# A change to a kernel

A Trainium2 kernel in raw Bass. Each change is traced through the code before it is run; then its result is given, and at the end why.

## The inputs

From the reference program:

~~~python
D_MODEL = 1024
BATCH = 1
SEQ = 512
DEPTH = 1
D_MIX = D_MODEL
A_WIDTH = D_MIX // 4
A_GROUPS = 4
A_GROUP_DIM = A_WIDTH // A_GROUPS
A_CHUNK = 128
B_WIDTH = D_MIX // 4
B_EXPAND = 64
B_HEADS = B_WIDTH // B_EXPAND
B_KDIM = B_EXPAND
B_VDIM = B_WIDTH // B_HEADS
B_FDIM = B_HEADS * B_KDIM
B_CHUNK = 128
C_WIDTH = D_MIX - A_WIDTH - B_WIDTH
C_HEAD_DIM = 64
C_HEADS = C_WIDTH // C_HEAD_DIM
C_BLOCK = 128
COL_WIDTHS = (A_WIDTH, A_WIDTH, A_WIDTH,
              B_FDIM, B_FDIM, B_WIDTH, B_WIDTH,
              C_WIDTH, C_WIDTH, C_WIDTH, C_WIDTH, C_HEADS)
D_IN = 3 * A_WIDTH + 2 * B_FDIM + 2 * B_WIDTH + 4 * C_WIDTH + C_HEADS
NORM_EPS = 1e-6
F_FLOOR = 1e-30
DEPTH_2 = 2
GRID_W = 64
BLOCK_Q = 128
EPS = 1e-6
N_BRANCH = 4
A_HEADS = 4
A_DH = 128
A_WIDTH_2 = A_HEADS * A_DH
A_CONV = 3
B_HEADS_2 = 8
B_KV = 2
B_DH = 64
B_WIDTH_2 = B_HEADS_2 * B_DH
ROPE_THETA = 10000.0
C_HEADS_2 = 8
C_DH = 64
C_WIDTH_2 = C_HEADS_2 * C_DH
C_WIN_R = 8
C_WIN_C = 16
D_HEADS = 4
def setup_inputs(seed=0):
    out = dict(first_inputs(seed))
    for name, value in second_inputs(seed + 1).items():
        if name != "x":
            out[name + "_2"] = value
    return out
def setup_inputs(seed=0):
    import zlib
    import numpy as np
    out = dict(_drawn_inputs(seed))
    spreads = {}
    factors = {'gmlp_ln_g': 8.0,
     'gmlp_ln_b': 8.0,
     'gmlp_b_s': 2.868,
     'hgrn_onorm_g': 3.458,
     'a_norm_g_2': 6.76,
     'b_qnorm_g_2': 8.0,
     'b_knorm_g_2': 8.0,
     'c_rpb_2': 51.767,
     'd_lambda_k1_2': 3.116,
     'd_subln_g_2': 4.403,
     'norm2_g_2': 2.961,
     'final_g_2': 8.186}
    for name, (base, spread) in spreads.items():
        noise = np.random.default_rng([zlib.crc32(name.encode()), seed]).standard_normal(out[name].shape)
        drawn = base * np.exp(spread * noise) if base else spread * noise
        out[name] = jnp.asarray(drawn.astype(out[name].dtype))
    for name, factor in factors.items():
        out[name] = (out[name] * factor).astype(out[name].dtype)
    return out
~~~

## The kernel

This version passes the check below. Parts that the changes do not touch are left out, as marked.

~~~python
from contextlib import ExitStack
import numpy as np
import concourse.bass as bass
from concourse import mybir
F32 = mybir.dt.float32
F32R = mybir.dt.float32r
BF16 = mybir.dt.bfloat16
U32 = mybir.dt.uint32
ACT = mybir.ActivationFunctionType
ALU = mybir.AluOpType
AX = mybir.AxisListType.X
P = 128
SEQ = 512
NT = SEQ // P
# ... lines 15 to 18 left out
BIG = 1e30
# ... lines 20 to 22 left out
DH = 64
SCALE = DH ** -0.5
# ... lines 25 to 45 left out
GATE_ROWS = 36
SPLIT_ROWS = 64 + GATE_ROWS
GATE_BANK = 5
class Block:
    def __init__(self, name, weight, row0, kchunks, col0, cols, orient, src="h", gates=False, order=None, by_tile=False, bank0=0,
                 beside=None):
        self.name, self.weight, self.row0, self.kchunks = name, weight, row0, kchunks
        self.col0, self.cols, self.orient, self.src, self.gates = col0, cols, orient, src, gates
# ... lines 54 to 88 left out
        for half in range(2):
            out[f"G{b}{half}"] = Block(f"G{b}{half}", w, 0, KD, COL2["GL"] + 1024 * b + 512 * half, 512, "feat")
            out[f"U{b}{half}"] = Block(f"U{b}{half}", f"w_up_{'abcd'[b]}_2:{l}", 0, 4, 512 * half, 512, "feat", "y")
    for half in range(2):
        out[f"O{half}"] = Block(f"O{half}", f"w_out_2:{l}", 0, KD, 512 * half, 512, "tok", by_tile=half == 1)
# ... lines 94 to 97 left out
        for half in range(2):
            out[f"FD{f}{half}"] = Block(f"FD{f}{half}", f"w_ffn_down_2:{l}", FFN_COL0[f], n // P, 512 * half,
                                        512, "tok", "y", by_tile=half == 1 and f == len(FFN_COLS) - 1)
# ... lines 101 to 137 left out
class Count:
# ... lines 139 to 143 left out
    def at(self, name):
        return self.seen.get(name, 0)
# ... lines 146 to 154 left out
def by_column(z):
    return z.rearrange("p (r c) -> p c r", c=GRID_C)
def column_rows(z):
    return z.rearrange("p (c r) -> p c r", r=GRID_R)
def diff_items():
    return [dict(kind="diff", h=h, t=t, comp=c, kmax=SEQ, head=h, q=((4 * c + h) // 2, h % 2),
# ... lines 161 to 163 left out
    return [(it["q"], it["k"]) for it in items[::NT]]
def keeps_k(items, g):
    rows = row_groups(items)
# ... lines 167 to 172 stand in the diff
    return [y0 + sum(weighs(it) for it in items[:s]) for s in range(len(items))]
def first_slot(it):
    return NT * (it["h"] % 2) + it["t"]
# ... lines 176 to 184 left out
def scan_step(s):
    h, j, back = s // 8, s % 8 // 2, s % 2
    lo, hi = (0, (j + 1) * P) if back else (j * P, SEQ)
# ... lines 188 to 202 left out
def build(nc, a, out):
# ... lines 204 to 209 left out
    with ctx:
# ... lines 211 to 216 left out
        yH = sb("yH", [P, 4, SEQ], F32R)
        yL = sb("yL", [P, 4, SEQ], F32R)
# ... lines 219 to 224 left out
        ytok = sb("ytok", [P, NT, SEQ])
        tab = sb("tab", [P, BIAS0 + 2 * BIAS_W])
        sbufS = sb("sbufS", [P, 3, SEQ])
        sbufPT = sb("sbufPT", [P, 2, SEQ])
# ... lines 229 to 237 left out
        at = [0]
# ... lines 239 to 261 left out
        lsum = cols(8)
        lsum0 = cols(2 * NT)
        rs = cols(4)
# ... lines 265 to 309 left out
        bank = [ctx.enter_context(nc.psum_tensor(f"bank{i}", [P, SEQ], F32)) for i in range(8)]
        SC, TP, PV = 4, 6, 7
# ... lines 312 to 326 left out
        names = """
            x_tile0 x_tile1 x_tile2 x_tile3 ident_norm consts masks_ready landed0 landed1 landed2 w_hi w_lo groups free0 free1 free2 free3 free4 free5
            act_step dve_step gp_step
            one_set half_ready norm_sq norm_ms norm_sd rstd_ready gained_ready xn_ready xn2_ready tp_done tp_hi tp_free
            left_ready right_ready
            sc_done hi_done split_done k_low_done mx_done ex_done pt_done ptev pv_done y_done
            tab_dma0 tab_dma1 bias_dma0 bias_dma1 table_ready mask_dma v_out v_moved e_done qk_done p_done o_done hh_done
            sq_ready ms_ready sd_ready conv_done conv_tanh merged_ready merged_hi merged_lo qk_ready row_abs row_log rows_ready pad_zero logits_done rowt_done rowt_read mcol_ready
            tanh_ready ropeq_ready y_ready hid_hi hid_ready
# ... lines 336 to 342 stand in the diff
        free = [S[f"free{j}"] for j in range(GATE_BANK + 1)]
        block = ctx.enter_context(nc.Block())
        def wsrc(b, k0, kn):
            name, _, l = b.weight.partition(":")
# ... lines 347 to 350 left out
        def raw_view(u):
            b, k0, kn, _ = units[u]
            return wraw[:, u % RAW_SLOTS, 0:kn * b.cols].rearrange("p (k n) -> p k n", k=kn)
        landed_at, parts_seen = [], [0] * RAW_SLOTS
        for u, (b, _, _, _) in enumerate(units):
            parts_seen[u % RAW_SLOTS] += len(b.parts)
            landed_at.append(16 * parts_seen[u % RAW_SLOTS])
        def w_views(u):
            b, k0, kn, _ = units[u]
# ... lines 360 to 386 left out
        def _(sp):
# ... lines 388 to 390 left out
            def weight(u):
                b, k0, kn, _ = units[u]
# ... lines 393 to 413 left out
        def _(pool):
# ... lines 415 to 488 left out
        def _(pe):
# ... lines 490 to 518 left out
            def dense(l, name, fresh=0, between=None, start=0, stop=None, each=None, hidden=None,
                      by_chunk=None, gated=None):
                b = by_name[(l, name)]
                chunk = n.at("tp") - fresh + sum(kn for _, kn in b.units[:start])
                if b.by_tile:
                    stop = len(b.units) - 2
                for i, (_, kn) in list(enumerate(b.units))[start:stop]:
                    chunk += kn
                    if fresh and not (by_chunk and i == 0):
                        pe.wait_ge(S["tp_free"], chunk)
                    if gated is not None:
                        pe.wait_ge(S["merged_lo"], gated + chunk - n.at("tp"))
                    for t in range(b.banks):
                        group(b, i, t, by_chunk if (i, t) == (0, 0) else None, hidden)
                        if each and (i, t) in each:
                            each[i, t]()
                    if between:
                        between(i)
                if b.by_tile:
                    for i, t in PAIR_ORDER:
                        group(b, stop + i, t)
            def transposes(src, chunks, ready, count, each=0, halves=True, banks=None):
                if count:
                    pe.wait_ge(S[ready], n(ready, count))
                for k in chunks if isinstance(chunks, tuple) else range(chunks):
                    if each:
                        pe.wait_ge(S[ready], n(ready, each))
                    i = n("tp") - 1
                    n("tp_hi", int(halves))
                    if i >= TR_BANKS:
                        pe.wait_ge(S["tp_free"], i - TR_BANKS + 1)
                    dst = bank[banks[k] if banks else SC + i % TR_BANKS]
                    for t in range(NT):
                        mm = pe.transpose(dst[:, t * P:(t + 1) * P], src[:, t, k * P:(k + 1) * P],
                                          ident[:, :])
                    mm.then_inc(S["tp_done"], 1)
            def normed(l, name, last=None, late_right=False):
# ... lines 556 to 558 left out
                for sem, count in (("tp", KD), ("tp_hi", KD), ("xn_ready", NT), ("xn2_ready", NT)):
# ... lines 560 to 580 left out
                def last_right():
                    pe.wait_ge(S["xn2_ready"], right + NT)
                    for k in (4, 5, 6):
                        turn(k, NT - 1).then_inc(S["tp_done"], 1)
# ... lines 585 to 587 left out
                for k in (0, 1, 2, 3):
                    turn(k, NT - 1).then_inc(S["tp_done"], 1)
                if not late_right:
                    last_right()
                for t in range(b.banks):
                    if t:
                        pe.wait_ge(S["tp_free"], c0 + t + 2)
# ... lines 595 to 598 left out
                    if t == 1:
                        for tt in range(NT):
                            mm = turn(7, tt)
                        mm.then_inc(S["tp_done"], 1)
                dense(l, name, KD, start=1)
            def softmax(items, v, side):
                i0 = n("items", len(items)) - len(items)
                nth_y = y_numbers(items, n)
                kind = items[0]["kind"]
                biased = kind in ("nat", "diff")
                pe.wait_ge(S["tp_free"], n.at("tp"))
                pe.wait_ge(S["low_zero"], n("low_zero"))
                for s in range(max(len(items) + 3, len(side))):
                    if s < len(items):
                        it, i = items[s], i0 + s
                        if i >= 2:
                            pe.wait_ge(S["mx_done" if biased else "ex_done"], i - 1)
                        if s in (0, 1):
                            pe.wait_ge(S["ex_done"], i0)
                        kmax, dst = it["kmax"], bank[SC + i % 2]
                        tok = slice(it["t"] * P, (it["t"] + 1) * P)
# ... lines 620 to 624 left out
                        keys = slice(it.get("key0", 0), it.get("key0", 0) + kmax)
                        pe.matmul(dst[:, 0:kmax], q_split[slot][:, tok], k_twice[slot][:, keys], start=True, stop=False)
                        mm = pe.matmul(dst[:, 0:kmax], q_split[slot][:, tok], k_low[slot][:, keys], start=False,
                                       stop=kind != "fox")
                        if kind == "fox":
                            pe.matmul(dst[:, 0:kmax], row_sel[0:SPLIT_ROWS, it["h"]:it["h"] + 1].to_broadcast(
                                [SPLIT_ROWS, P]), row_nm[0:SPLIT_ROWS, 0:kmax], start=False, stop=True)
                            mm = pe.matmul(dst[:, kmax - P:kmax], ident16[:, :], causal16[:, :], start=False, stop=True,
                                           skip_group_check=True)
                        mm.then_inc(S["sc_done"], 1)
                    if s < len(side) and side[s]:
                        group(*side[s])
                    if 2 <= s < len(items) + 2 and weighs(items[s - 2]):
# ... lines 638 to 643 stand in the diff
                            pe.wait_ge(S["ptev"], y)
                        for c in range(it["kmax"] // P):
                            mm = pe.transpose(bank[TP][:, c * P:(c + 1) * P], sbufS[:, y % 3, c * P:(c + 1) * P],
                                              ident[:, :])
                        mm.then_inc(S["pt_done"], 1)
                    if 3 <= s < len(items) + 3 and weighs(items[s - 3]):
                        it, y = items[s - 3], nth_y[s - 3]
                        pe.wait_ge(S["ptev"], y + 1)
                        if y >= 1:
                            pe.wait_ge(S["y_done"], y)
# ... lines 654 to 661 stand in the diff
                if t in (0, 3):
                    return v1[:, c + 2 * (t // 3), :]
                return v2[:, c + t - 1, :]
            def evacuated(b):
                for j in range(b.banks):
                    pe.wait_ge(free[j], b.nth[j] + 1)
            def mlstm(l, side):
                i0 = 32 * l
                for s in range(36):
                    if s < 32:
                        i, (h, j, back, lo, hi) = i0 + s, scan_step(s)
# ... lines 673 to 682 left out
                    if s in SCAN_VALUES:
                        h, t, back = SCAN_VALUES[s]
                        nth = i0 + SCAN_ORDER.index((h, t, back))
                        pe.wait_ge(S["p_done"], i0 + (8 * (h + 1) if back else s))
# ... lines 687 to 693 left out
                        for sj in srcs:
                            mm = pe.matmul(dst[:, 0:P + 1], pmat[:, back, sj, t * P:(t + 1) * P],
                                           v1a[:, sj, h, :], start=sj == srcs[0], stop=sj == srcs[-1])
                        mm.then_inc(S["o_done"], 1)
            def hgrn_keys():
                pe.wait_ge(S["ke_ready"], 1)
                for m in range(3):
                    for g in range(2):
                        mm = pe.transpose(bank[TP + m // 2][:, (2 * (m % 2) + g) * P:(2 * (m % 2) + g + 1) * P],
                                          ke[:, g, m * P:(m + 1) * P], ident[:, :])
                    mm.then_inc(S["keT_done"], 1)
            def hgrn_updates():
                pe.wait_ge(S["keT_read"], 2)
                for m in range(3):
                    for g in range(2):
                        mm = pe.matmul(bank[SC + m // 2][:, (2 * (m % 2) + g) * P:(2 * (m % 2) + g + 1) * P],
                                       keT[:, m, g, :], vi[:, m, g * P:(g + 1) * P], start=True, stop=True)
                    mm.then_inc(S["upd_done"], 1)
            def hgrn_level(lev):
                def level():
# ... lines 714 to 719 left out
                    for h in range(4):
# ... lines 721 to 723 left out
                        for m in range(NT):
                            tok = slice(m * P, (m + 1) * P)
                            mm = pe.matmul(bank[SC + h][:, tok], kl[r, h // 2, tok], ql[r, h // 2, tok], start=True,
                                           stop=True)
                        mm.then_inc(S["lvl_done"], 1)
                return level
            def hgrn_out(*chunks):
                pe.wait_ge(S["lvl_used"], 4 * (LEVELS + 1))
                for m in chunks:
                    if m >= 2:
                        pe.wait_ge(S["ho_read"], 2 * (m - 1))
                    tok = slice(m * P, (m + 1) * P)
                    dst = [bank[SC + 2 * (m % 2) + h % 2][:, (h // 2) * DH:(h // 2 + 1) * DH] for h in range(4)]
                    for h in range(4):
                        mm = pe.matmul(dst[h], ssc[:, h, m, :], vi[:, m, h * DH:(h + 1) * DH], start=True, stop=m == 0)
                        if m:
                            r = slice(DH * (h % 2), DH * (h % 2) + DH)
                            mm = pe.matmul(dst[h], qe[r, h // 2, tok], states[r, m - 1, h // 2, :],
                                           start=False, stop=True)
                    mm.then_inc(S["ho_done"], 1)
            def gmlp():
                pe.wait_ge(S["vn_ready"], 1)
                pe.wait_ge(S["tp_free"], n.at("tp"))
                for g in range(4):
                    mm = pe.matmul(bank[TP + g // 2][:, (g % 2) * 256:(g % 2) * 256 + 256],
                                   gflat[:, g * P:(g + 1) * P], vv[:, :, g * DH:(g + 1) * DH], start=True, stop=True)
                    mm.then_inc(S["mix_done"], 1)
# ... lines 751 to 763 left out
            pe.wait_ge(S["y_done"], n.at("ys"))
# ... lines 765 to 771 left out
            for l in range(DEPTH):
# ... lines 773 to 777 left out
                def logit_rows(i):
                    if i == 0:
                        evacuated(B("BKV")[0])
                        for t in range(NT):
                            mm = pe.transpose(bank[GATE_BANK][0:SPLIT_ROWS, t * P:(t + 1) * P],
                                              gate_tok[:, t, 0:SPLIT_ROWS], ident[:, :])
                        mm.then_inc(S["logits_done"], 1)
                dense(L, "BQ", between=logit_rows)
                def row_columns(i):
                    if i == 0:
                        pe.wait_ge(S["rows_ready"], l + 1)
                        for t in range(NT):
                            for w, row in enumerate((row_w, row_m)):
                                mm = pe.transpose(bank[TP][:, (2 * t + w) * GATE_ROWS:(2 * t + w + 1) * GATE_ROWS],
                                                  row[:, t * P:(t + 1) * P], ident[0:GATE_ROWS, 0:GATE_ROWS])
                        mm.then_inc(S["rowt_done"], 1)
# ... lines 794 to 801 left out
                pe.wait_ge(S["tp_free"], n.at("tp"))
# ... lines 803 to 806 left out
                transposes(ytok, 4, "y_ready", NT)
                dense(L, "CK", start=3)
                dense(L, "U00", 4)
# ... lines 810 to 829 stand in the diff
                evacuated(B("DV")[0])
                softmax(diff_items(), v2, side_groups(B("G30", "G31"), done=1, idle=DIFF_IDLE))
                def head(h):
                    transposes(ytok, (h,), "y_ready", 0, each=1, banks=Y_BANKS)
                first = n.at("tp_hi"), n.at("tp")
# ... lines 835 to 841 left out
                for name in ffn_order()[1:]:
                    hidden = None
                    if name.startswith("FD") and name.endswith("0"):
                        banks = B("FU" + name[2])[0].banks
# ... lines 846 to 848 left out
        def _(act):
# ... lines 850 to 854 left out
            def split(u):
                if u >= len(units):
                    return
                b, k0, kn, _ = units[u]
# ... lines 859 to 867 left out
                else:
                    width = kn * b.cols
                    A(wH[:, u % W_SLOTS, 0:width], wraw[:, u % RAW_SLOTS, 0:width], ACT.Copy).then_inc(S["w_hi"], 1)
            def ready(b, t):
                act.wait_ge(S["groups"], group_end(b, t))
            def dense(l, name, evac=None, between=None, start=0, stop=None):
                b = by_name[(l, name)]
                for i in list(range(len(b.units)))[start:stop]:
                    split(b.first_unit + i + LOOK)
                    if between:
                        between(i)
                if evac:
                    for t in range(b.banks):
                        ready(b, t)
                        evac(b, t)
            def copy_to(dst):
                def evac(b, t):
                    A(dst(t), bank[t][:, 0:b.cols] if b.orient == "tok" else bank[t][:, :], ACT.Copy).then_inc(free[t], 1)
                return evac
            def columns_to(dst):
                def evac(b, t):
                    A(column_rows(dst(t)), by_column(bank[t][:, :]), ACT.Copy).then_inc(free[t], 1)
# ... lines 890 to 896 left out
            def tanh_half(b, t, cols):
                scratch_free()
                src = bank[t][:, cols]
                A(tanh_out[0][:, len(taken) % 2, 0:src.shape[1]], src, ACT.Tanh, scale=0.5).then_inc(S["tanh_ready"], 1)
                taken.append((b, t))
            def mean_square(src, dst):
                A(sflat[:, 0:SEQ], src, ACT.Square, scale=D ** -0.5, accum_out=dst).then_inc(S["norm_sq"], 1)
# ... lines 904 to 907 left out
            def last_rows(l, name, then=lambda t: ()):
# ... lines 909 to 911 left out
                for t in range(NT):
                    if t == NT - 1:
                        split(b.first_unit + len(b.units))
                    act.wait_ge(free[t], b.nth[t] + 1)
                    mean_square(x[:, t, SEQ:D], ss[:, t:t + 1])
# ... lines 917 to 931 stand in the diff
                        hi_chunks((5, 6, 7), hH, lambda k: gain[:, k:k + 1], NORM_BANKS)
                    if between:
                        between(i)
                hi_chunks((0, 1, 2, 3, 4), hH, lambda k: gain[:, k:k + 1], NORM_BANKS)
                dense(l, name, evac, rest)
            def gates(side, s):
                if s < len(side) and side[s]:
# ... lines 939 to 941 left out
                    if i == 3 and b.name[0] == "G":
                        half = int(b.name[2])
                        ready(b, t)
                        A(gbuf[:, t, half * SEQ:(half + 1) * SEQ], bank[t][:, :], ACT.Tanh, scale=0.5).then_inc(
                            free[t], 1)
            def second_k(items, g, k):
                ki, half = row_groups(items)[g][1]
                A(k_twice[g % 2][DH:P, :], k[DH * half:DH * half + DH, ki, :], ACT.Copy).then_inc(S["hi_done"], 1)
            def split_rows(items, g, q, k, blocks=(), after=None):
# ... lines 951 to 957 left out
                else:
                    act.wait_ge(S["sc_done"], n.at("items") - len(items) + NT * (g - 1))
                ins = A(q_split[g % 2][r, :], q[r, qi, :], ACT.Copy,
                        scale=1.0 if items[0]["kind"] in ("nat", "diff") else SCALE)
                if not keeps_k(items, g):
                    A(k_twice[g % 2][0:DH, :], k[r, ki, :], ACT.Copy)
                    if items[0]["kind"] == "fox" and g >= 2:
                        return
                    ins = A(k_twice[g % 2][DH:P, :], k[r, ki, :], ACT.Copy)
# ... lines 967 to 972 left out
            def softmax(items, side, q=None, k=None, extra=None):
                i0 = n("items", len(items)) - len(items)
# ... lines 975 to 980 stand in the diff
                        kmax, bias = it["kmax"], nm[:, i % 8:i % 8 + 1]
                        if weighs(it):
                            if y >= 3:
                                act.wait_ge(S["pt_done"], y - 2)
                            if y >= 8:
                                act.wait_ge(S["y_done"], y - 7)
                            dst, total = sbufS[:, y % 3, 0:kmax], lsum[:, y % 8:y % 8 + 1]
                        else:
                            j = first_slot(it)
                            if it["h"] >= 2:
                                act.wait_ge(S["y_done"], nth_y[0] + j + 1)
# ... lines 992 to 996 left out
                        ins.then_inc(S["ex_done"], 1)
                    if 2 <= s < len(items) + 2 and weighs(items[s - 2]):
                        it, y = items[s - 2], nth_y[s - 2]
                        act.wait_ge(S["pt_done"], y + 1)
                        if y >= 2:
                            act.wait_ge(S["pv_done"], y - 1)
                        A(sbufPT[:, y % 2, 0:it["kmax"]], bank[TP][:, 0:it["kmax"]], ACT.Copy).then_inc(S["ptev"], 1)
# ... lines 1004 to 1008 left out
                    if kind == "diff" and 5 <= s < len(items) + 5 and weighs(items[s - 5]):
                        it, y = items[s - 5], nth_y[s - 5]
                        act.wait_ge(S["y_done"], y + 1)
# ... lines 1012 to 1018 left out
            for t in range(NT):
# ... lines 1020 to 1022 left out
                if t == 1:
                    act.wait_ge(S["rstd_ready"], 1)
                    A(xn[:, 0, SEQ:D], x[:, 0, SEQ:D], ACT.Copy, scale=rstd[:, 0:1]).then_inc(S["xn2_ready"], 1)
# ... lines 1026 to 1038 left out
            def gate_exp(i):
                if i == 0:
                    act.wait_ge(S["z_ready"], 1)
                    A(gflat[:, 1024:2048], gflat[:, 0:1024], ACT.Exp, scale=-1.0).then_inc(S["ez_ready"], 1)
# ... lines 1043 to 1144 left out
            for l in range(DEPTH):
# ... lines 1146 to 1157 left out
                def conv_tanh(i):
                    slot = (n("conv_done") - 1) % 2
                    act.wait_ge(S["conv_done"], n.at("conv_done"))
                    A(sbufPT[:, slot, :], sbufS[:, slot, :], ACT.Tanh, scale=0.5).then_inc(S["conv_tanh"], 1)
                def bkv_evac(b, t):
# ... lines 1163 to 1167 left out
                    A(v2b[:, t, :], bank[t][:, P:2 * P], ACT.Copy).then_inc(free[t], 1)
# ... lines 1169 to 1180 left out
                def squares(i):
                    if i == 0:
                        act.wait_ge(S["qk_ready"], 9 * l + 5)
                        for t in range(NT):
# ... lines 1185 to 1188 left out
                            A(sbufS[:, t % 2, :], qraw[:, t, :], ACT.Square).then_inc(S["sq_ready"], 1)
                        n("sq_taken", 2)
                        A(sbufPT[:, 0, :], gflat[:, 2048:2560], ACT.Square).then_inc(S["sq_ready"], 1)
# ... lines 1192 to 1196 left out
                dense(L, "AK", copy_to(lambda t: k1[:, t, :]), between=squares)
                def av_between(i):
                    if i == 1:
# ... lines 1200 to 1211 stand in the diff
                                        bank[SC + c % TR_BANKS][64 * g:64 * g + 64, :], ACT.Copy)
                                if (g, half) != (1, 1):
                                    step(ins)
                        ins.then_inc(S["tp_free"], 1)
# ... lines 1216 to 1218 left out
                dense(L, "AV", lambda b, t: A(v1a[:, t, :, 0:P], bank[t][:, :].rearrange("p (h d) -> p h d", h=4),
                                              ACT.Copy).then_inc(free[t], 1), between=av_between)
                for s in range(36):
                    if s < 32:
                        i, (h, j, back, lo, hi) = 32 * l + s, scan_step(s)
                        if s == 0:
                            act.wait_ge(S["scan_rows"], 32 * (l + 1))
# ... lines 1226 to 1230 left out
                        A(sbufS[:, i % 3, lo:hi], highest[back][:, h, lo:hi], ACT.Exp, bias=wcol[:, col:col + 1],
                          scale=-1.0).then_inc(S["e_done"], 1)
# ... lines 1233 to 1242 left out
                dense(L, "AO", lambda b, t: tanh_half(b, t, slice(0, SEQ)), ln_roots)
                dense(L, "CK", stop=3)
                hi_chunks(4, yH, lambda k: g_anorm[l][:, k:k + 1])
                dense(L, "CK", columns_to(lambda t: k1[:, t, :]), start=3)
                dense(L, "U00")
                dense(L, "U01")
# ... lines 1249 to 1262 stand in the diff
                diff_rows = first_rows(diff_items(), q2, k2, B("DK"), B("U21")[0])
                dense(L, "G30", between=lambda i: [diff_rows(2), diff_rows(3)], stop=1)
# ... lines 1265 to 1268 left out
                def drain(s):
                    if s == 33:
                        head_roots(slice(0, 3))
                    elif s == 35:
                        hi_chunks((0,), yH, lambda k: g_sub[l], Y_BANKS)
# ... lines 1274 to 1277 left out
                def gated_hi(half):
                    def between(i):
                        if i == 0:
                            for t in range(NT):
                                act.wait_ge(S["merged_ready"], n("merged_ready"))
                                A(hH[:, NT * half + t, :], merged[:, t, half * SEQ:(half + 1) * SEQ], ACT.Copy,
                                  scale=0.5).then_inc(S["merged_hi"], 1)
# ... lines 1285 to 1297 left out
                for name in ffn_order():
# ... lines 1299 to 1302 left out
                    elif name[:2] == "FU":
                        def fu_evac(b, t):
                            act.wait_ge(free[b.bank0 + t], b.nth[b.bank0 + t] + 1)
                            A(yH[:, t, :], sbufS[:, t % 2, :], ACT.Copy).then_inc(S["hid_hi"], 1)
# ... lines 1307 to 1315 left out
        def _(dve):
            n = Count()
            V = nc.vector
            def then(ins):
                ins.then_inc(S["dve_step"], 1)
                dve.wait_ge(S["dve_step"], n("dve_step"))
            def split(u):
                if u >= len(units):
                    return
                b, k0, kn, _ = units[u]
# ... lines 1326 to 1345 left out
            def dense(l, name, evac=None, between=None, start=0, stop=None):
                b = by_name[(l, name)]
                for i in list(range(len(b.units)))[start:stop]:
                    split(b.first_unit + i + LOOK)
                    if between:
                        between(i)
                if evac:
                    for t in range(b.banks):
                        ready(b, t)
                        evac(b, t)
# ... lines 1356 to 1385 left out
            def reciprocal_root(t, root):
                dve.wait_ge(S["norm_sd"], n("norm_sd"))
                V.reciprocal(rstd[:, t:t + 1], root[:, t:t + 1]).then_inc(S["rstd_ready"], 1)
# ... lines 1389 to 1398 left out
            def last_rows(l, name, each=xn_rows, between=None):
# ... lines 1400 to 1409 left out
                each(1)
                each(2)
# ... lines 1412 to 1429 stand in the diff
                        lo_chunks((5, 6, 7), hH, hL, lambda k: gain[:, k:k + 1], NORM_BANKS)
                    if between:
                        between(i)
                lo_chunks((0, 1, 2, 3), hH, hL, lambda k: gain[:, k:k + 1], NORM_BANKS)
                for t, right in rights:
                    xn_right(t, right)
                lo_chunks((4,), hH, hL, lambda k: gain[:, k:k + 1], NORM_BANKS)
                dense(l, name, evac, rest)
            tanhs = [0]
            tanh_out = [sbufPT]
# ... lines 1440 to 1461 left out
            def split_rows(items, g, q, k):
                (qi, half), (ki, _) = row_groups(items)[g]
                r, other = slice(DH * half, DH * half + DH), slice(DH * (1 - half), DH * (1 - half) + DH)
# ... lines 1465 to 1480 left out
            def nat_table(h, kinds):
                if kinds[0] == 0:
                    dve.wait_ge(S[f"bias_dma{h % 2}"], n(f"bias{h % 2}", 16))
                for j in kinds:
# ... lines 1485 to 1487 left out
                    ins = V.scalar_tensor_tensor(out=column_rows(nat_tables[h % 2][j]), in0=bias, scalar=1.0 / SCALE,
# ... lines 1489 to 1493 left out
            def softmax(l, items, side, q=None, k=None, extra=None):
                i0 = n("items", len(items)) - len(items)
                nth_y = y_numbers(items, n)
# ... lines 1497 to 1503 stand in the diff
                        total = lsum0[:, j:j + 1] if it["comp"] else lsum[:, y % 8:y % 8 + 1]
                        src = bank[PV][:, 0:w]
                        dve.wait_ge(S["pv_done"], y + 1)
                        then(V.reciprocal(r, total))
                        if kind == "fox":
                            dst = merged[:, it["t"], SEQ + it["y"]:SEQ + it["y"] + w]
                            V.scalar_tensor_tensor(out=dst, in0=src, scalar=r, in1=dst, op0=ALU.mult,
                                                   op1=ALU.mult).then_inc(S["y_done"], 1)
                        else:
                            dst = ytok[:, it["t"], it["y"]:it["y"] + w]
                            V.tensor_scalar(dst, src, r, None, ALU.mult).then_inc(S["y_done"], 1)
                    if s < len(items):
                        it, i, y = items[s], i0 + s, nth_y[s]
                        kmax, lowest = it["kmax"], nm[:, i % 8:i % 8 + 1]
                        if kind == "diff" and it["comp"] == 0 and it["t"] == 0:
                            dve.wait_ge(S[f"tab_dma{it['h'] % 2}"], n(f"tab{it['h'] % 2}", 16))
                        if i >= 8:
                            dve.wait_ge(S["ex_done"], i - 7)
                        dve.wait_ge(S["sc_done"], i + 1)
                        if kind in ("nat", "diff"):
# ... lines 1524 to 1532 left out
                            if kind == "nat":
                                table = nat_tables[it["h"] % 2][NAT_TYPE[it["t"]]][:, ::-1]
                            else:
                                table = alibi_tables[it["h"] % 2][:, it["t"] * P:it["t"] * P + SEQ][:, ::-1]
                            V.tensor_tensor_reduce(biased, bank[SC + i % 2][:, 0:kmax], table, -SCALE, BIG, ALU.add, ALU.min,
                                                   lowest).then_inc(S["mx_done"], 1)
# ... lines 1539 to 1544 stand in the diff
                        dve.wait_ge(S["ex_done"], i0 + s)
                        then(V.reciprocal(c, lsum[:, y % 8:y % 8 + 1]))
                        then(V.scalar_tensor_tensor(out=c, in0=c, scalar=lsum0[:, j:j + 1], in1=lam[l], op0=ALU.mult,
                                                    op1=ALU.mult))
                        V.scalar_tensor_tensor(out=sbufS[:, y % 3, :], in0=sbufS[:, y % 3, :], scalar=c,
# ... lines 1550 to 1554 left out
                    if kind == "nat" and s % NT in (0, 3) and s // NT + 1 < HEADS:
# ... lines 1556 to 1558 left out
                    if s < len(side) and side[s] and side[s][2] == 1:
                        b, u, _ = side[s]
# ... lines 1561 to 1577 left out
            def gated_lo(half):
                def between(i):
                    if i == 0:
                        for t in range(NT):
                            dve.wait_ge(S["merged_hi"], n("merged_hi"))
                            k = NT * half + t
                            V.scalar_tensor_tensor(out=hL[:, k, :], in0=merged[:, t, half * SEQ:(half + 1) * SEQ],
                                                   scalar=0.5, in1=hH[:, k, :].bitcast(F32), op0=ALU.mult,
                                                   op1=ALU.subtract).then_inc(S["merged_lo"], 1)
# ... lines 1587 to 1879 left out
            for l in range(DEPTH):
# ... lines 1881 to 2024 left out
                for s in range(36):
                    if s < 32:
                        i, (h, j, back, lo, hi) = 32 * l + s, scan_step(s)
                        dve.wait_ge(S["m_done"], i + 1)
# ... lines 2029 to 2053 left out
                    if s % 4 == 1:
                        b, u, _ = side_groups(B("G00", "G01"), B("CQ")[0])[s]
                        split(b.first_unit + u + LOOK)
                y_g, _, mean = per_group(yflat, yflat, st32c[:, 0:16], 16)
                def ln_mean(i):
                    if i == 1:
                        group_sums(st32c[:, 0:16], yflat, 16)
                        then(V.tensor_scalar(st32c[:, 0:16], st32c[:, 0:16], 1.0 / P, None, ALU.mult))
                        V.tensor_tensor(y_g, y_g, mean, ALU.subtract).then_inc(S["ms_ready"], 1)
# ... lines 2063 to 2073 left out
                def ao_evac(b, t):
                    silu(ytok[:, t, :], ytok[:, t, :], b, t)
                    evacuated(b, t)
                    z, _, r = per_group(ytok[:, t, :], ytok[:, t, :], st32b[:, 4 * t:4 * t + 4], 4)
# ... lines 2078 to 2080 left out
                lo_chunks(4, yH, yL, lambda k: g_anorm[l][:, k:k + 1])
                dense(L, "CK", start=3)
                dense(L, "U00", merge(L, 0, 0))
                dense(L, "U01", merge(L, 0, 1))
# ... lines 2085 to 2091 stand in the diff
                nat_rows = first_rows(nat_items(), q1, k1)
                if l == 0:
                    dve.wait_ge(S["mask_dma"], 48)
                def table0_and_rows(i):
                    if i < 2:
                        nat_table(0, ((0, 1), (2,))[i])
                    nat_rows(i)
# ... lines 2099 to 2105 stand in the diff
                diff_rows = first_rows(diff_items(), q2, k2)
                dense(L, "G30", between=lambda i: [diff_rows(2), diff_rows(3)], stop=1)
                def by_head(z, heads):
# ... lines 2109 to 2147 left out
                for name in ffn_order():
# ... lines 2149 to 2152 left out
                    elif name[:2] == "FU":
                        def hid_lo(t):
                            dve.wait_ge(S["hid_hi"], n("hid_hi"))
                            V.tensor_tensor(yL[:, t, :], sbufS[:, t % 2, :], yH[:, t, :].bitcast(F32),
                                            ALU.subtract).then_inc(S["hid_ready"], 1)
                        def fu_evac(b, t):
                            if t >= 2:
                                dve.wait_ge(S["hid_ready"], n.at("hid_hi"))
                            V.scalar_tensor_tensor(out=sbufS[:, t % 2, :], in0=bank[b.bank0 + t][:, :], scalar=0.5,
                                                   in1=ytok[:, t, :], op0=ALU.mult, op1=ALU.mult).then_inc(
# ... lines 2163 to 2176 left out
def constants():
# ... lines 2178 to 2184 left out
    nat = np.where(inside[:, ::-1], f(0), f(-BIG)).astype(f)
    tok = np.arange(SEQ)
# ... lines 2187 to 2242 left out
~~~

## The check

Each version is built for the chip and then run in the instruction-level simulator with its race detector on. The run must end, and the outputs must be finite and agree with the reference within bounds. A version can fail by a data race, a semaphore race, a deadlock, NaN or inf, wrong values, a read of memory that it has not written, or a refusal by the build. The simulator fills memory that was never written with NaN and refuses most reads of bytes that still belong to an earlier tile.

## Change 1, to the kernel above

~~~diff
--- before.py
+++ after.py
@@ -167,6 +167,11 @@
     return g >= 2 and rows[g][1] == rows[g - 2][1]
 def weighs(it):
     return not (it["kind"] == "diff" and it["comp"] == 0)
+def by_feature(kind):
+    return kind in ("gqa", "nat")
+def feature_rows(it):
+    own = DH * (it["h"] % 2)
+    return slice(own, own + DH), slice(DH - own, 2 * DH - own), it["h"] // 2, slice(it["t"] * P, (it["t"] + 1) * P)
 def y_numbers(items, n):
     y0 = n.at("ys")
     n("ys", sum(weighs(it) for it in items))
@@ -336,7 +341,7 @@
             z_ready ez_ready ln_ready lb_ready d_ready ed_ready lvl_ready lvl_done lvl_used
             ke_ready keT_done keT_read upd_done st_ready ho_done ho_read late gin gsq gin2 sq_taken
             vn_ready mix_done lam_dot lam_exp out_done a_ready y_squared low_zero
-            scan_out scan_rows m_done
+            scan_out scan_rows m_done p_scaled half_moved
         """.split()
         S = {n: ctx.enter_context(nc.semaphore(n)) for n in names}
         landed = [S["landed0"], S["landed1"], S["landed2"]]
@@ -638,6 +643,8 @@
                         it, y = items[s - 2], nth_y[s - 2]
                         if kind == "diff":
                             pe.wait_ge(S["a_ready"], n("a_ready"))
+                        elif by_feature(kind):
+                            pe.wait_ge(S["p_scaled"], n("p_scaled"))
                         else:
                             pe.wait_ge(S["ex_done"], i0 + s - 1)
                         if y >= 1:
@@ -654,8 +661,14 @@
                         nk = it["kmax"] // P
                         c0, w = it["v"]
                         for c in range(nk):
+                            if by_feature(kind):
+                                half = slice(DH * (c % 2), DH * (c % 2) + DH)
+                                keys = nat_values(it["t"], c) if kind == "nat" else v[:, c, :]
+                                mm = pe.matmul(bank[PV][half, it["t"] * P:(it["t"] + 1) * P], keys[:, c0:c0 + w],
+                                               sbufPT[:, y % 2, c * P:(c + 1) * P], start=c < 2, stop=c >= nk - 2)
+                                continue
                             mm = pe.matmul(bank[PV][:, 0:w], sbufPT[:, y % 2, c * P:(c + 1) * P],
-                                           (nat_values(it["t"], c) if kind == "nat" else v[:, c, :])[:, c0:c0 + w],
+                                           v[:, c, c0:c0 + w],
                                            start=c == 0, stop=c == nk - 1)
                         mm.then_inc(S["pv_done"], 1)
             def nat_values(t, c):
@@ -810,20 +823,18 @@
                 dense(L, "U01")
                 dense(L, "CV")
                 softmax(gqa_items(), v2b, side_groups(B("G10", "G11"), B("DQ")[0]))
-                dense(L, "DQ", start=1, stop=3)
-                pe.wait_ge(S["y_done"], n.at("ys"))
-                transposes(ytok, 4, None, 0)
-                dense(L, "DQ", start=3)
+                dense(L, "DQ", start=1)
+                n("tp", 4)
+                n("tp_hi", 4)
                 dense(L, "U10", 4)
                 dense(L, "U11")
                 dense(L, "DK")
                 evacuated(B("CV")[0])
                 pe.wait_ge(S["v_moved"], 112 * (l + 1))
                 softmax(nat_items(), None, side_groups(B("G20", "G21"), B("DV")[0]))
-                dense(L, "DV", start=1, stop=3)
-                pe.wait_ge(S["y_done"], n.at("ys"))
-                transposes(ytok, 4, None, 0)
-                dense(L, "DV", start=3)
+                dense(L, "DV", start=1)
+                n("tp", 4)
+                n("tp_hi", 4)
                 dense(L, "U20", 4)
                 dense(L, "U21")
                 dense(L, "G30", stop=1)
@@ -917,15 +928,21 @@
                     root(t)
                     for done in then(t):
                         done()
-            def hi_chunks(chunks, dst, scale, banks=None, columns=False):
+            def hi_chunks(chunks, dst, scale, banks=None):
                 for k in chunks if isinstance(chunks, tuple) else range(chunks):
                     i = n("tp") - 1
-                    act.wait_ge(S["tp_done"], i + 1)
+                    act.wait_ge(S["tp_done"], n("tp_done"))
                     src = bank[banks[k] if banks else SC + i % TR_BANKS]
+                    A(dst[:, k, :], src[:, :], ACT.Copy, scale=scale(k)).then_inc(S["tp_hi"], 1)
+            def turned_hi(columns=False):
+                act.wait_ge(S["y_done"], n.at("ys"))
+                for k in range(4):
+                    n("tp")
                     if columns:
-                        A(by_column(dst[:, k, :]), column_rows(src[:, :]), ACT.Copy).then_inc(S["tp_hi"], 1)
+                        hi = A(by_column(yH[:, k, :]), column_rows(ytok[:, k, :]), ACT.Copy)
                     else:
-                        A(dst[:, k, :], src[:, :], ACT.Copy, scale=scale(k)).then_inc(S["tp_hi"], 1)
+                        hi = A(yH[:, k, :], ytok[:, k, :], ACT.Copy)
+                    hi.then_inc(S["tp_hi"], 1)
             def normed(l, name, gain, evac=None, between=None):
                 def rest(i):
                     if i == 0:
@@ -975,6 +992,11 @@
                 nth_y = y_numbers(items, n)
                 kind = items[0]["kind"]
                 for s in range(max(len(items) + 5, len(side))):
+                    if 4 <= s < len(items) + 4 and by_feature(kind):
+                        y = nth_y[s - 4]
+                        own, other, g, tok = feature_rows(items[s - 4])
+                        act.wait_ge(S["pv_done"], y + 1)
+                        A(ytok[own, g, tok], bank[PV][other, tok], ACT.Copy).then_inc(S["half_moved"], 1)
                     if s < len(items):
                         it, i, y = items[s], i0 + s, nth_y[s]
                         act.wait_ge(S["mx_done"], i + 1)
@@ -1200,12 +1222,12 @@
                         conv_tanh(4)
                         for k in range(4):
                             c = n("tp") - 1
-                            act.wait_ge(S["tp_done"], c + 1)
+                            act.wait_ge(S["tp_done"], n("tp_done"))
                             A(q2[:, k, :], bank[SC + c % TR_BANKS][:, :], ACT.Copy).then_inc(S["tp_free"], 1)
                     elif i == 2:
                         conv_tanh(5)
                         c = n("tp") - 1
-                        act.wait_ge(S["tp_done"], c + 1)
+                        act.wait_ge(S["tp_done"], n("tp_done"))
                         for g in range(2):
                             for half in range(2):
                                 ins = A(k2b[64 * half:64 * half + 64, g, :],
@@ -1249,14 +1271,14 @@
                 dense(L, "CV", copy_to(lambda t: v1[:, t, :]), first_rows(gqa_items(), q2, k2b, (), B("U01")[0]))
                 softmax(gqa_items(), side_groups(B("G10", "G11"), B("DQ")[0]), q2, k2b)
                 dense(L, "DQ", start=1, stop=3)
-                hi_chunks(4, yH, lambda k: 1.0)
+                turned_hi()
                 dense(L, "DQ", copy_to(lambda t: q2[:, t, :]), start=3)
                 dense(L, "U10")
                 dense(L, "U11")
                 dense(L, "DK", copy_to(lambda t: k2[:, t, :]), first_rows(nat_items(), q1, k1, B("CK"), B("U11")[0]))
                 softmax(nat_items(), side_groups(B("G20", "G21"), B("DV")[0]), q1, k1)
                 dense(L, "DV", start=1, stop=3)
-                hi_chunks(4, yH, None, columns=True)
+                turned_hi(columns=True)
                 dense(L, "DV", copy_to(lambda t: v2[:, t, :]), start=3)
                 dense(L, "U20")
                 dense(L, "U21")
@@ -1412,18 +1434,22 @@
                 add(3)
                 split(b.first_unit + len(b.units))
                 each(3)
-            def lo_chunks(chunks, hi, lo, scale, banks=None, columns=False):
+            def lo_chunks(chunks, hi, lo, scale, banks=None):
                 for k in chunks if isinstance(chunks, tuple) else range(chunks):
                     i = n("tp") - 1
                     dve.wait_ge(S["tp_hi"], n("tp_hi"))
                     src = bank[banks[k] if banks else SC + i % TR_BANKS]
-                    if columns:
-                        V.tensor_tensor(by_column(lo[:, k, :]), column_rows(src[:, :]),
-                                        by_column(hi[:, k, :].bitcast(F32)), ALU.subtract).then_inc(S["tp_free"], 1)
-                        continue
                     V.scalar_tensor_tensor(out=lo[:, k, :], in0=src[:, :], scalar=scale(k),
                                            in1=hi[:, k, :].bitcast(F32), op0=ALU.mult, op1=ALU.subtract).then_inc(
                         S["tp_free"], 1)
+            def turned_lo(columns=False):
+                for k in range(4):
+                    n("tp")
+                    dve.wait_ge(S["tp_hi"], n("tp_hi"))
+                    lo, y, hi = yL[:, k, :], ytok[:, k, :], yH[:, k, :].bitcast(F32)
+                    if columns:
+                        lo, y, hi = by_column(lo), column_rows(y), by_column(hi)
+                    V.tensor_tensor(lo, y, hi, ALU.subtract).then_inc(S["tp_free"], 1)
             def normed(l, name, gain, evac=None, between=None, rights=()):
                 def rest(i):
                     if i == 0:
@@ -1497,7 +1523,13 @@
                 a0 = n.at("a_ready")
                 kind = items[0]["kind"]
                 for s in range(max(len(items) + 4, len(side) + 1)):
-                    if 4 <= s < len(items) + 4 and weighs(items[s - 4]):
+                    if 4 <= s < len(items) + 4 and by_feature(kind):
+                        y = nth_y[s - 4]
+                        own, _, g, tok = feature_rows(items[s - 4])
+                        dve.wait_ge(S["half_moved"], n("half_moved"))
+                        V.tensor_tensor(ytok[own, g, tok], ytok[own, g, tok], bank[PV][own, tok], ALU.add).then_inc(
+                            S["y_done"], 1)
+                    elif 4 <= s < len(items) + 4 and weighs(items[s - 4]):
                         it, y = items[s - 4], nth_y[s - 4]
                         w, r = it["v"][1], rs[:, y % 4:y % 4 + 1]
                         j = first_slot(it)
@@ -1539,6 +1571,12 @@
                         else:
                             V.tensor_reduce(lowest, bank[SC + i % 2][:, 0:kmax], AX, ALU.max, negate=True).then_inc(
                                 S["mx_done"], 1)
+                    if 1 <= s <= len(items) and by_feature(kind):
+                        it, y = items[s - 1], nth_y[s - 1]
+                        r, p = rs[:, y % 4:y % 4 + 1], sbufS[:, y % 3, 0:it["kmax"]]
+                        dve.wait_ge(S["ex_done"], i0 + s)
+                        then(V.reciprocal(r, lsum[:, y % 8:y % 8 + 1]))
+                        V.tensor_scalar(p, p, r, None, ALU.mult).then_inc(S["p_scaled"], 1)
                     if 1 <= s <= len(items) and items[s - 1]["comp"] == 1:
                         it, y = items[s - 1], nth_y[s - 1]
                         c, j = weight1[:, y % 2:y % 2 + 1], first_slot(it)
@@ -2085,7 +2123,7 @@
                 dense(L, "CV", between=first_rows(gqa_items(), q2, k2b))
                 softmax(l, gqa_items(), side_groups(B("G10", "G11"), B("DQ")[0]), q2, k2b)
                 dense(L, "DQ", start=1, stop=3)
-                lo_chunks(4, yH, yL, lambda k: 1.0)
+                turned_lo()
                 dense(L, "DQ", start=3)
                 dense(L, "U10", merge(L, 1, 0))
                 dense(L, "U11", merge(L, 1, 1))
@@ -2099,7 +2137,7 @@
                 dense(L, "DK", between=table0_and_rows)
                 softmax(l, nat_items(), side_groups(B("G20", "G21"), B("DV")[0]), q1, k1)
                 dense(L, "DV", start=1, stop=3)
-                lo_chunks(4, yH, yL, None, columns=True)
+                turned_lo(columns=True)
                 dense(L, "DV", start=3)
                 dense(L, "U20", merge(L, 2, 0))
                 dense(L, "U21", merge(L, 2, 1))
~~~

### Trace

1. Hunks in order.
- `by_feature`, `feature_rows`: own rows, other rows, chunk `h // 2`, token slice.
- New semaphores `p_scaled`, `half_moved`.
- PE transpose of P waits on `p_scaled` for gqa and nat.
- PE PV matmul writes `bank[PV][half, t*P:(t+1)*P]`, with V stationary, `start=c < 2`, `stop=c >= nk - 2`.
- PE drops `y_done` wait and `transposes(ytok, 4, None, 0)` twice and bumps `tp`, `tp_hi` by 4.
- ACT `hi_chunks` counts `tp_done` separately; `turned_hi` copies `ytok` to `yH`.
- ACT softmax copies `bank[PV][other, tok]` to `ytok[own, g, tok]`.
- Two ACT `tp_done` waits use `n("tp_done")`.
- ACT calls `turned_hi`.
- DVE `turned_lo` writes `yL`, increments `tp_free`.
- DVE adds `bank[PV][own, tok]` into `ytok`, increments `y_done`.
- DVE scales `sbufS` in place by `rs`, increments `p_scaled`.
- DVE calls `turned_lo`.

2. PV accumulation. For nk=4: c=0 rows 0:64 start, c=1 rows 64:128 start, c=2 rows 0:64 stop, c=3 rows 64:128 stop. Does the second start clear the first group's bits? The Trainium skill, PSUM — Partial Sum Buffer, states that a first matmul clears bits only in the quadrants it writes. c=0 covers quadrants 0-1 and c=1 covers 2-3, so the groups are independent. For nk=3, c=1 is start and stop, c=2 adds and stops; for nk=2 each half is one matmul. Both halves are written whenever nk≥2. The values of kmax are left out. Shapes: lhsT is [128 keys, w], rhs is [128, 128], output is [64, 128] at partition 0 or 64. This requires w=64, which agrees with `B_DH` and `C_DH`.

3. Bank 7 ordering. PE item y waits `y_done >= y`. That count comes from the DVE add of item y-1, which waits `half_moved`. That count comes from the ACT copy, which waits `pv_done >= y`. The chain is PE write, ACT read, DVE read, next PE write, so no two engines overlap on the bank. The ACT copy of item y+1 needs `pv_done >= y+2`, whose matmul waited `y_done >= y+1`, and that closes ACT against the previous DVE read. The copy moves 64 partitions between halves, the same operand form as `second_k` (`k_twice[g % 2][DH:P, :]` from rows 0:64). The add has one PSUM input, and all three operands start at `own`.

4. Progress, with i0=y0=0. ACT step s: copy(s-4), exp(s), ptev(s-2). DVE step s: add(s-4), max(s), scale(s-1). PE step s: scores(s), transpose(s-2), PV(s-3).
- s=2: the transpose of item 0 waits `p_scaled >= 1` from DVE step 1, which waits `ex_done >= 1` from ACT step 0.
- s=4: ACT copy(0) waits `pv_done >= 1` from PE step 3, which needs `ptev >= 1` from ACT step 2.
- s=10: PE PV(7) waits `y_done >= 7`, the add(6) at the head of DVE step 10, fed by copy(6) at the head of ACT step 10, fed by PV(6) in PE step 9. ACT exp(10) waits `y_done >= 3`, long met.
- Last item N-1: copy and add fall at s=N+3. The ACT range reaches N+4 and the DVE range at least N+3.
Every wait points to an earlier step or an earlier position, so no cycle forms.

5. `sbufS`, `rs`, `lsum`. The scale of item y follows `ex_done >= i0+s`, which is exp of item s-1. The reciprocal-to-scale read is guarded by `then`. Exp(y+3) reuses slot y%3 after `pt_done >= y+1`, and that transpose waited on `p_scaled`. Does reciprocal(y+4) overwrite `rs[:, y%4]` unordered with scale(y)? Between them, `then` of reciprocal(y+1) waits for a later instruction on the strict FIFO queue, and also `ex_done` of item y+4 follows `pt_done >= y+2`, hence `p_scaled`. `lsum` slot y%8 is rewritten after `y_done >= y+1`, downstream of the reciprocal. On entry to gqa, earlier `rs` readers are earlier DVE work separated by `then` waits. The DVE target `biased` for nat is defined in lines left out.

6. Counters. PE and DVE both advance `n("p_scaled")` once per item, and `half_moved` gets one ACT increment per DVE count. `tp_done` now falls 4, then 8, behind `tp`. All three printed ACT waiters take `n("tp_done")`; before the first removed block this equals `i + 1`, provided every consumer counts. Whether another `tp_done` waiter or an ACT `n("tp")` sits in lines left out cannot be seen. `tp`, `tp_hi` and `tp_free` still advance by 4 on all engines. Bank choice `SC + i % TR_BANKS` uses `tp`, which is equal on PE, ACT and DVE.

7. `tp_free` has two incrementers. Can a PE wait be met by the wrong ones? `turned_lo` increments follow `tp_hi`, which follows `y_done`, which follows this softmax's PE work behind `pe.wait_ge(S["tp_free"], n.at("tp"))`. All earlier increments have therefore landed, and the four new ones come from DVE alone. `dense(L, "U10", 4)` starts at chunk `tp - 4` and waits for chunk plus kn, which covers `yL` and, through `tp_hi`, `yH`.

8. Waits removed with the transposes: `y_done`, `tp_free` for bank reuse, and the `tp_done` that gated the `yH` write. Does `turned_hi` overwrite `yH` while U00/U01 (or U10/U11) still read it? Those matmuls precede the softmax on PE, matmuls complete in program order, and `y_done >= ys` follows the last `pv_done`. `yL` follows through `tp_hi`. The `ytok` reads in `turned_hi` cover ACT copies and DVE adds, all behind the final `y_done`, since DVE runs in order. DQ and DV groups use banks guarded by `free`, not the dropped waits.

9. `ytok` reuse, with ACT as a new writer. The first gqa copy follows `pv_done`, after PE waited `tp_free >= tp`, which covers branch A's transposes of `ytok`. The first nat copy follows the same wait, now including the four `turned_lo` reads. The `turned_hi` reads are covered because `turned_lo` waited on them. The diff softmax begins with that wait as well, and its `ytok` writes follow `pv_done`.

10. Values. Head h lands in chunk h//2, rows 64*(h%2), which is feature 64h. The earlier layout used column `it["y"]` transposed, whose definition is left out; 64h is the natural concatenation. Eight heads by four token tiles fill all of `ytok` [128, 4, 512] before it is read. For nat, tokens were the free axis of the bank in column order and are now the free axis of `ytok[:, k, :]`, so `column_rows` applies unchanged. Normalising P before PV is linear and stays fp32.

11. Weighing. No printed line shows a race, a cycle, or an illegal operand. The riskiest new access is the ACT read of `bank[PV][other, tok]` between PE and DVE, closed by `act.wait_ge(S["pv_done"], y + 1)`, `dve.wait_ge(S["half_moved"], ...)` and `pe.wait_ge(S["y_done"], y)`. Residual risk lies in unseen `tp_done` users and in the two open groups sharing a bank. The forecast is a pass.

Verdict before the run: it passes the check (chance of passing: 75 in 100).

### Result

The version passed the check. It also gave the right result on a Trainium2 chip.

## Why change 1 passed

A near version failed with a data race:

~~~text
PsumBankConflict: PSUM bank conflict (core 0): PE WRITE(bank7) and the earlier Activation READ(bank7) both use PSUM bank 7, partitions 64-95, and nothing orders them: the earlier instruction is Activation instruction #434 and engine PE is only synchronized with Activation instructions through #433.
Prior Instruction I-16147 : ACT Activation wait:S[pv_done]>=33 out=[dt.float32@ytok_set:[[2048, 64], [1, 128]]] in=[dt.float32@bank7_set+32768:[[512, 64], [1, 128]], 0, 1, 0] func=ActivationFunctionType.Copy  update:S[half_moved]++1
[cut]
~~~

From that version to this one:

~~~diff
--- before.py
+++ after.py
@@ -657,8 +657,5 @@
                         it, y = items[s - 3], nth_y[s - 3]
                         pe.wait_ge(S["ptev"], y + 1)
-                        if by_feature(kind) and s >= 4:
-                            if s >= 3 + NT:
-                                pe.wait_ge(S["y_done"], y + 1 - NT)
-                        elif y >= 1:
+                        if y >= 1:
                             pe.wait_ge(S["y_done"], y)
                         nk = it["kmax"] // P
~~~

The PV matmuls of gqa and nat now write only `bank[PV][half, it["t"] * P:(it["t"] + 1) * P]`, so consecutive items use disjoint columns of bank 7. That makes it tempting to let PE run ahead of the readers. The rule comes from the Trainium skill, PSUM — Partial Sum Buffer: two engines on one bank × quadrant collide even at different addresses, so the guard goes by bank and quadrant. The line `pe.wait_ge(S["y_done"], y)` keeps it. Item y's matmuls wait for the DVE add of item y-1, which waited on `half_moved` from the ACT copy of `bank[PV][other, tok]`.

The near version guards by column only. For `s >= 4` it waits on no `y_done` count, only on `ptev`, until `s >= 3 + NT`, and then for `y + 1 - NT`, the item four back that used the same token columns. The message shows the result. The ACT copy waits `S[pv_done]>=33`, so y = 32. It reads bank 7 from offset 32768 = 64 × 512, partitions 64 to 127, and updates `half_moved`. The PE write is not named; it is likely the c=1 matmul of item 33 (s = 4), which writes rows 64:128 with no `y_done` wait. Message and skill page agree. No chip run of the near version is shown; the passing version ran on the chip correctly.

The trace in hindsight. The forecast was right. Step 3 decided it: the chain PE write, ACT copy, DVE add, next PE write, closed by `pe.wait_ge(S["y_done"], y)`, is the line the near version relaxed. Step 11 named that access as the riskiest. One detail of step 6 is false: DVE never calls `n("p_scaled")`; only PE counts it, and DVE increments the semaphore once per item with `.then_inc(S["p_scaled"], 1)`, so the counts still balance. Step 2 rested on unseen kmax and w, step 5 on the unseen `biased`, step 6 on unseen `tp_done` users, and step 10 guessed `it["y"]` as 64h. The pass and the correct chip run settle these doubts, along with the two open accumulation groups in different quadrants of bank 7.

To carry over. When a change gives consecutive matmul results disjoint columns of one PSUM bank, check that each PE write still waits for every ACT and DVE read of the previous item in that bank × quadrant, not only for the last reader of the same columns.
